# A change to a kernel

A Trainium2 kernel in raw Bass. Each change is traced through the code before it is run; then its result is given, and at the end why.

## The inputs

From the reference program:

~~~python
D_MODEL = 1024
BATCH = 1
SEQ = 256
DEPTH = 1
CONV_A_WIDTH = 512
CONV_A_K = 3
DN_HEADS = 8
DN_DK = 128
DN_DV = 128
DN_CONV_K = 5
CHUNK = 64
DN_QK = DN_HEADS * DN_DK
DN_VW = DN_HEADS * DN_DV
N_BRANCH = 2
D_FF = 2816
N_MOD = 9
EPS = 1e-6
SPLIT_SIZES = (
    CONV_A_WIDTH,
    CONV_A_WIDTH,
    CONV_A_WIDTH,
    2 * DN_QK + DN_VW,
    DN_VW,
    4 * DN_HEADS,
    N_BRANCH * D_MODEL,
)
IN_COLS = sum(SPLIT_SIZES)
SPLIT_OFFSETS = tuple(int(v) for v in np.cumsum(SPLIT_SIZES)[:-1])
DEPTH_2 = 2
N_MIXERS = 2
N_ATTN_LAYERS = (DEPTH_2 + 1) // 2
N_MLSTM_LAYERS = DEPTH_2 // 2
DA_HEADS = 8
DA_HEAD_DIM = 64
DA_V_DIM = 2 * DA_HEAD_DIM
DA_PROJ = 3 * DA_HEADS * 2 * DA_HEAD_DIM
Q_BLOCK = 128
REL_BUCKETS = 32
REL_MAX_DIST = 128
ML_HEADS = 4
ML_V_DIM = D_MODEL // ML_HEADS
ML_QK_DIM = ML_V_DIM // 2
ML_CHUNK = 64
CONV_WIDTH = 4
ML_QK_WIDTH = 2 * ML_HEADS * ML_QK_DIM
ML_V_WIDTH = ML_HEADS * ML_V_DIM
D_FF_2 = 4 * D_MODEL
_drawn_inputs = setup_inputs
def setup_inputs(seed=0):
    out = dict(first_inputs(seed))
    for name, value in second_inputs(seed + 1).items():
        if name != "x":
            out[name + "_2"] = value
    return out
def setup_inputs(seed=0):
    import zlib
    import numpy as np
    out = dict(_drawn_inputs(seed))
    spreads = {}
    factors = {'norm_ffn1': 4.169,
     'dn_norm': 8.0,
     'norm_ffn2': 7.014,
     'attn_lambda_q1_2': 8.0,
     'mlstm_norm_2': 2.844,
     'mlstm_b_i_2': 64.0,
     'mlstm_conv_b_2': 33.446,
     'mlstm_head_norm_2': 3.848}
    for name, (base, spread) in spreads.items():
        noise = np.random.default_rng([zlib.crc32(name.encode()), seed]).standard_normal(out[name].shape)
        drawn = base * np.exp(spread * noise) if base else spread * noise
        out[name] = __import__('jax').numpy.asarray(drawn.astype(out[name].dtype))
    for name, factor in factors.items():
        out[name] = (out[name] * factor).astype(out[name].dtype)
    return out
~~~

## The kernel

This version passes the check below. Parts that the changes do not touch are left out, as marked.

~~~python
from contextlib import ExitStack
import concourse.bass as bass
import numpy as np
from concourse import mybir
F32 = mybir.dt.float32
F32R = mybir.dt.float32r
ALU = mybir.AluOpType
ACT = mybir.ActivationFunctionType
AX = mybir.AxisListType
P = 128
S = 256
D = 1024
# ... lines 13 to 19 left out
CH = 64
HG = 4
# ... lines 22 to 40 left out
    same = (half[:, None] == half[None, :])
# ... lines 42 to 60 left out
    at, cols = {}, 0
    for k, v in parts.items():
        at[k] = (cols, v.shape[1])
# ... lines 64 to 78 left out
    after = np.where(k[None, :] >= q[:, None], 0.0, NEG)
# ... lines 80 to 83 left out
    at, cols = {}, 0
    for n, v in parts.items():
        at[n] = (cols, v.shape[1])
# ... lines 87 to 90 left out
        self.engine, self.sem, self.n = engine, sem, 0
# ... lines 92 to 97 left out
        self.engine, self.sem, self.n = engine, sem, {}
# ... lines 99 to 103 left out
        self.slab, self.slabs, self.loads, self.sums, self.key = {}, [], [], {}, []
        self.uses, self.due = [0, 0, 0, 0], []
        self.shared, self.seen = {}, {0: 0, 1: 0, 10: 0}
    def weight(self, key, w, k0, nk, col, wide=False):
# ... lines 108 to 127 left out
        self.sums[key] = (b, self.uses[at] if at else self.uses[0] // 2)
# ... lines 129 to 140 left out
    def bank(self, *key):
        return self.sums[key]
def make_plan(A):
# ... lines 144 to 154 left out
    def columns(name, w, n, col=0):
# ... lines 156 to 218 left out
    for part in range(2):
        for j in range(2):
            plan.weight(("ao", part, j), A["attn_w_out_2"][0], 4 * part, 4, 2 * j * SLAB, True)
            plan.group("ao", part, j, 0)
            plan.group("ao", part, j, 1)
# ... lines 224 to 262 left out
def build(nc, A, out):
# ... lines 264 to 272 left out
    with ctx:
# ... lines 274 to 333 left out
        ktm = at("ktm", [P, 2, HG, P], F32, dl)
        vtm = at("vtm", [P, 2, HG, P], F32, dl + 4 * KB)
        decb = at("decb", [P, 4, HG, CH], F32, dl + 8 * KB)
        dec = at("dec", [P, 4, HG, CH], F32, dl + 12 * KB)
        st = at("st", [P, 2, HG, P], F32, dl + 8 * KB)
        bmat = at("bmat", [P, 4, HG, CH], F32, dl + 16 * KB)
        tmpc = at("tmpc", [P, 4, HG, CH], F32, dl + 20 * KB)
        oacc = at("oacc", [P, 2, HG, P], F32, dl + 20 * KB)
# ... lines 342 to 344 left out
        rr = at("rr", [P, HG, P], F32, dl + 24 * KB)
        vn = at("vn", [P, HG, P], F32, dl + 26 * KB)
# ... lines 347 to 349 left out
        vns = at("vns", [P, HG, P], F32, dl + 32 * KB)
        t3 = at("t3", [P, HG, P], F32, dl + 36 * KB)
        t1 = at("t1", [P, HG, P], F32, dl + 38 * KB)
        zs = [at("zs0", [P, HG, S], F32, dl + 40 * KB), at("zs1", [P, HG, S], F32, 92 * KB)]
        attm = at("attm", [P, 4, HG, CH], F32, 88 * KB)
# ... lines 355 to 391 left out
        ytm = [at(f"ytm{i}", [P, 2, S], F32, big + (57 + 2 * i) * KB) for i in range(2)]
        def row_at(p):
            return arow[4 if p == 13 else p % 2 + (2 if p in (14, 15) else 0)]
        def cs2(name):
            a, n = C2_at[name]
            return cst2[:, a - 384:a - 384 + n]
        ps = [ctx.enter_context(nc.psum_tensor(f"ps{i}", [P, 512], F32)) for i in range(8)]
        def bank(i):
            return ps[i][:, :]
        def two(b):
            return bank(b).rearrange("p (k t) -> p k t", k=2)
        SEM = {}
        def s(name):
            if name not in SEM:
                SEM[name] = ctx.enter_context(nc.semaphore(name))
            return SEM[name]
        raw_loaded = [s(f"raw_loaded{r}") for r in range(SLOTS)]
        bank_free = {b: s(f"bank_free{b}") for b in (0, 1, 5, 6, 10, 13)}
# ... lines 410 to 415 left out
        TB, TX, TAB, TE, TG, TGN, TBN, TGS, TEG, TED, TES = range(11)
        TRK = TG
# ... lines 418 to 421 left out
        def pslice(ap, p):
            return ap[:, p * P:(p + 1) * P]
        def chunk(ap, c):
            o = (0, 2, 3, 1)[c] * CH
            return ap[:, o:o + CH]
        PAIR = [0, 1, 1, 0]
# ... lines 428 to 433 stand in the diff
            i = load_of[what]
            e.wait_ge(raw_loaded[i % SLOTS], 16 * (i // SLOTS) + 16)
            return i % SLOTS
        def raw_half(n, h):
            w, k0, nk, col, wide = plan.slabs[n]
            r = load_of[("weight", n)] % SLOTS
            if wide:
# ... lines 441 to 447 left out
        def low_ready(n, h):
            if h:
                return s("lo_ready1"), sum(raw_half(m, 1)[1] for m in range(n + 1))
            if by_pool(n):
                return s("lo_ready_pool"), by_gpsimd.index(n) + 1
            return s("lo_ready0"), by_vector.index(n) + 1
# ... lines 454 to 468 left out
        def _(sp):
            def load(i):
                kind, n = plan.loads[i]
                r = i % SLOTS
                if i >= SLOTS:
                    before, m = plan.loads[i - SLOTS]
                    if before == "ada":
                        p, a = divmod(m, 2)
                        if p in BY_VECTOR:
                            sp.wait_ge(s("row_sums"), 2 * BY_VECTOR.index(p) + a + 1)
                        else:
                            sp.wait_ge(s("ada_sums"), 2 * BY_TENSOR.index(p) + a + 1)
# ... lines 481 to 489 left out
                w, k0, nk, col, wide = plan.slabs[n]
                w = w.rearrange("(k p) n -> p k n", p=P)
                if wide:
# ... lines 493 to 496 left out
            for i in range(len(plan.loads)):
# ... lines 498 to 505 left out
                if 17 <= i < 21:
                    j, n = i - 17, ("a_log_fwd", "a_log_bwd", "dt_bias_fwd", "dt_bias_bwd")[i - 17]
                    sp.dma_start(abc[:, j, :], A[n].broadcast_to([P, HD])).then_inc(s("abc_in"), 16)
                if 21 <= i < 25:
                    j, n = i - 21, ("q1", "q2", "k1", "k2")[i - 21]
                    sp.dma_start(lamv[:, j, :], A[f"attn_lambda_{n}_2"].broadcast_to([P, 64])).then_inc(s("small_in"), 16)
# ... lines 512 to 519 left out
            for t in range(2):
                sp.wait_ge(s(f"y_ready{t}"), 2)
                cols = slice(t * 512, t * 512 + 512)
# ... lines 523 to 527 left out
        def _(pool):
            pool.memset(cpad, 0.0).then_inc(s("cpad_zero"), 1)
            for n in range(LAST + 1):
# ... lines 531 to 537 left out
                if plan.key[n][0] == "aqkv" and 4 <= AQKV.index(plan.key[n][1]) < 8:
                    if AQKV.index(plan.key[n][1]) == 4:
                        pool.wait_ge(s("first_rstd"), 1)
                    c = AQKV.index(plan.key[n][1]) - 4
# ... lines 542 to 548 left out
        def _(pe):
# ... lines 550 to 564 left out
            def mod_sums(p):
                if p in BY_VECTOR:
                    pe.wait_ge(s("row_sums"), 2 * BY_VECTOR.index(p) + 2)
# ... lines 568 to 575 left out
            def half(n, h, b, hl, first, last, ready=None, between={}):
                w, k0, nk, col, wide = plan.slabs[n]
                i = (2 * n + h) % HALVES
                sem, count = low_ready(n, h)
                ks = range(0, 4) if wide else kparts(nk)[h]
# ... lines 581 to 611 left out
            def u_ready(norm):
                return s("u_ready"), 8 * SPLIT.index(norm), 1
# ... lines 614 to 623 left out
            def squares(norm, tiles=(0, 1, 6, 7)):
                v = NORMS.index(norm)
# ... lines 626 to 744 left out
            def mixer():
# ... lines 746 to 768 left out
                follow.next("d_dp")
                columns("wb", 4, U, (s("yb_ready"), 0, 4))
                columns("wo", 4, (lambda k: mg_hl[:, k]), (s("mg_ready"), 0, 2), then="ffn2", pair=16)
            def gates():
                pe.wait_ge(s("wba_in"), 16)
                pe.wait_ge(s("uf_full"), 1)
                for p in range(2):
                    for side, rows in enumerate(SIDES):
# ... lines 777 to 794 left out
            def delta(hh, fill):
                H = [hh * HG + h for h in range(HG)]
                idn = cs("ident")
                if hh:
                    follow.next("d_dp")
                pe.wait_ge(s("silu_done"), 4 + 6 * hh)
                for p in range(2):
                    for h in range(HG):
                        for side in range(2):
# ... lines 804 to 806 left out
                            pe.matmul(bank(6)[SIDES[side], o:o + CH], kc, kc, start=True, stop=True)
                            mm = pe.matmul(bank(7)[SIDES[side], o:o + CH], kc, chunk(qkv[:, H[h], :], c),
# ... lines 809 to 817 left out
                follow.next("d_ap")
# ... lines 819 to 827 left out
                def over(rows, n):
                    return rows if n < 2 else SIDES[1 - SIDES.index(rows)]
                def pieces(b, left, right, into, out_of):
                    for q in range(2):
                        for h in range(HG):
                            for rows in SIDES:
                                for j in range(2):
# ... lines 835 to 839 left out
                                    if q == 1 and h == HG - 1 and rows == SIDES[1]:
# ... lines 841 to 843 left out
                follow.next("d_dp")
                for _ in range(2):
                    follow.next("d_ap")
                pieces(4, pcs, unit, stay, stay)
                fill("a5")
                follow.next("d_ap")
                pe.wait_ge(s("silu_done"), 6 + 6 * hh)
                turned(2, 2 * HD)
                follow.next("d_dp")
                for j in range(2):
                    follow.next("d_ap")
                for level in range(5):
                    if level:
                        for j in range(2):
                            follow.next("d_dp")
                    pieces(4, bmat, unit, over, stay)
                    if not level:
                        follow.next("d_dp")
                    pieces(6, amat, lambda rows, n, h: bmat[rows, n, h, :], over, stay)
                    fill(f"p{level}")
                    for j in range(2):
                        follow.next("d_ap")
                        follow.next("d_dp")
                    pieces(2, tmat, lambda rows, n, h: pcs[rows, n, h, :], stay, over)
                    fill(f"l{level}")
                for j in range(2):
                    follow.next("d_dp")
                for n in range(4):
                    p = PAIR[n]
                    fill(f"s{n}a")
                    if n:
                        for b, base in ((2, HD), (3, 0)):
                            follow.next("d_dp")
                            for h in range(HG):
                                for d in range(2):
                                    side = side_of(n, d)
                                    c = 3 - p if side else p
                                    mm = pe.matmul(bank(b)[SIDES[side], h * P:(h + 1) * P],
                                                   chunk(qkv[:, base + H[h], :], c), st[:, d, h, :],
                                                   start=True, stop=True)
# ... lines 884 to 908 stand in the diff
                    spread(1)
                fill("e")
                for p in range(2):
                    follow.next("d_dp")
                    for h in range(HG):
                        mm = pe.transpose(bank(2 + p)[:, h * P:(h + 1) * P], oacc[:, p, h, :], idn)
                    mm.then_inc(s("d_pd"), 1)
            def attention():
# ... lines 917 to 919 left out
                def scores(h):
# ... lines 921 to 923 left out
                    for blk, (o, n) in enumerate(((256, 128), (0, 256))):
                        for m in range(2):
                            r = slice(64 * m, 64 * m + 64)
# ... lines 927 to 959 left out
                def out_turned(part):
                    pe.wait_ge(s("a_on"), part + 1)
                    for h in range(4):
                        for t in range(2):
                            mm = pe.transpose(bank(OUT_BANKS[part][h // 2])[:, (h % 2) * S + t * P:(h % 2) * S + (t + 1) * P],
                                              otm[:, t, 4 * part + h, :], cs("ident"))
# ... lines 966 to 1023 left out
                for part in range(2):
                    for c in range(4):
                        b = open_bank("ao", part, c // 2, c % 2)
                        half(plan.slab[("ao", part, c // 2)], c % 2, b, lambda k: a_hl[k // 4][:, k % 4], True, True,
                             (s("a_ready"), 0, 2))
                        if part == 0:
# ... lines 1030 to 1155 left out
        def _(act):
            chain = Chain(act, s("act_order"))
            link = chain.link
            def split_hi(n, h):
# ... lines 1160 to 1167 left out
                act.copy(w_hi[t % HALVES][:, 0:k, :], src).then_inc(hi_ready, 1)
# ... lines 1169 to 1173 left out
            def low_out(key):
                b, before = plan.bank(*key)
                filled(key)
                for m in range(2):
                    op = act.copy(lowp[b != 10][:, m, :], two(b - 10 + m)[:, 1, :])
                op.then_inc(s(f"low_out{b}"), 1)
            def row_out(p):
                b, before = plan.bank("ada", p)
                act.wait_ge(s("ada_sums"), 2 * BY_TENSOR.index(p) + 2)
                if turn(p) >= 2:
                    act.wait_ge(s("mod_sums"), turn(p) - 1)
                act.copy(row_at(p), bank(b)).then_inc(bank_free[b], 1)
            def table(f):
                act.activation(act_mark, cc[:, 1:2], f)
            def norm(name):
                v = NORMS.index(name)
# ... lines 1190 to 1200 left out
            def shifted(name):
                first = 8 * SPLIT.index(name)
# ... lines 1203 to 1213 left out
            def fresh(name, key, c):
# ... lines 1215 to 1222 left out
                sl = slice(2 * c, 2 * c + 2)
# ... lines 1224 to 1229 left out
            def ffn(name, norm_name, then):
# ... lines 1231 to 1236 left out
                def mid(i):
                    act.wait_ge(s("mid_f"), MID[name] + i + 1)
                    act.copy(mid_hi[:, 2 * i:2 * i + 2, :], mt).then_inc(s("mid_hi_ready"), 1)
# ... lines 1240 to 1262 left out
            def evict(key, dst, f=None):
                b, _ = plan.bank(*key)
                filled(key)
                op = act.copy(dst, two(b)) if f is None else act.activation(dst, two(b), f)
# ... lines 1267 to 1301 left out
            link(act.copy(brow, bank(6)[0:8, 0:384]))
# ... lines 1303 to 1313 left out
            def take(kind, key, after):
                if kind == "qkv":
# ... lines 1316 to 1322 left out
                    act.copy(pad[n % 2][:, :, 2:2 + S], two(b))
# ... lines 1324 to 1329 left out
                elif kind == "b":
                    b, before = plan.bank(kind, key)
                    act.wait_ge(bank_free[b], before + 1)
                    sl = slice(2 * key, 2 * key + 2)
                    act.copy(ya_hl[:, sl, 0, :], yaf[:, sl, :]).then_inc(s("ya_hi_ready"), 1)
# ... lines 1335 to 1368 left out
            def mixer():
# ... lines 1370 to 1373 left out
                for i in range(HEADSTART):
                    next(pieces)
                    if i == 0:
                        act.wait_ge(s("u_ready"), 8 * SPLIT.index("mix") + 8)
# ... lines 1378 to 1382 left out
                    if i == 9:
                        act.wait_ge(s("brow_out"), 16)
                        act.dma_start(bias_dram, bias_row.broadcast_to([P, 8 * 384])).then_inc(s("bias_copies"), 16)
                    if i == 2:
                        row_out(13)
                    if i == 3:
                        act.wait_ge(s("ba_ps"), 1)
                        act.activation(tk(TB).rearrange("p (a b) -> p a b", a=2),
# ... lines 1391 to 1399 left out
                    if i == 7:
                        act.wait_ge(s("g_ps"), 1)
                        act.copy(tk(TGS), bank(4)[:, 0:32]).then_inc(s("gs_ready"), 1)
# ... lines 1403 to 1406 left out
                        act.activation(tk(TED), tk(TED), ACT.Exp).then_inc(s("eg_ready"), 1)
# ... lines 1408 to 1418 left out
                for j in range(4):
                    ahead(plan.slab[("wb", j)])
                    act.wait_ge(s("mg_f"), j + 1)
                    act.copy(mg_hi[:, 2 * j:2 * j + 2, :], yao[j // 2][:, 2 * (j % 2):2 * (j % 2) + 2, :])\
# ... lines 1423 to 1430 left out
            def heads_hi(c):
                act.copy(u_hi[:, 4 * c:4 * c + 4, :], qkv[:, 4 * c:4 * c + 4, :]).then_inc(s("yb_hi_ready"), 1)
            def delta(hh, fill):
                def b4(i):
                    return bank(i).rearrange("p (h c) -> p h c", h=HG)
                flat = lambda x: x.rearrange("q n h c -> q (n h c)")
                act.wait_ge(s("silu_done"), 4 + 6 * hh)
# ... lines 1438 to 1444 stand in the diff
                act.wait_ge(s("ssk_ready"), hh + 1)
                act.activation(tk(TE)[:, 0:8], tk(TX)[:, 16:24], ACT.Sqrt).then_inc(s("d_ad"), 1)
                fill("a1b")
                fill("a2")
                for j in range(2):
                    follow.next("d_pa")
                    act.copy(flat(amat[:, 2 * j:2 * j + 2]), bank(4 + j)).then_inc(s("d_ap"), 1)
                fill("a5")
                for p in range(2):
                    follow.next("d_pa")
                    op = act.copy(vtm[:, p, :, :], b4(2 + p))
                op.then_inc(s("d_ad"), 1)
                for level in range(5):
                    for j in range(2):
                        follow.next("d_pa")
                        act.copy(flat(tmat[:, 2 * j:2 * j + 2]), bank(4 + j)).then_inc(s("d_ap"), 1)
                    fill(f"p{level}")
                    fill(f"l{level}")
                for n in range(4):
                    fill(f"s{n}a")
                    if n:
                        follow.next("d_pa")
                        for h in range(HG):
                            e = tk(TEG).rearrange("q (n h) -> q n h", n=4)[:, n, hh * HG + h:hh * HG + h + 1]
                            op = act.activation(t3[:, h, :], bank(3)[:, h * P:(h + 1) * P], ACT.Copy, scale=e)
                        op.then_inc(s("d_ad"), 1)
                    fill(f"s{n}b")
                    follow.next("d_dp", (25 + 3 * hh, 4, 4, 4)[n])
                    act.copy(vn, b4(4)).then_inc(s("d_ap"), 1)
                    fill(f"s{n}c")
                if hh:
                    filled(("ga", 3))
                    heads_hi(0)
                fill("e0")
                follow.next("d_da")
                act.activation(tk(TE, 8), tk(TX, 8), ACT.Sqrt, bias=cc[:, 0:1], scale=1.0 / P).then_inc(s("d_ad"), 1)
                fill("e")
# ... lines 1482 to 1489 left out
            def mlp(name, norm_name, then):
                first = MID[name]
                def mid(j):
                    act.wait_ge(s("mid_f"), first + j + 1)
                    act.copy(mid_hi[:, 2 * j:2 * j + 2, :], (mt, mt2)[j % 2]).then_inc(s("mid_hi_ready"), 1)
# ... lines 1495 to 1507 left out
            def attention():
# ... lines 1509 to 1518 left out
                def values(g):
                    act.wait_ge(s("a_vT"), g + 1)
                    act.copy(vt2[:, :, 2 * g:2 * g + 2, :], bank(4).rearrange("p (t h c) -> p t h c", t=2, h=2))\
                        .then_inc(s("a_v"), 1)
                def turned(h):
# ... lines 1524 to 1526 left out
                    act.copy(aT[h % 4], bank(6)[:, 0:384]).then_inc(s("a_aT"), 1)
# ... lines 1528 to 1537 left out
                def roots(part):
                    act.wait_ge(s("a_o"), 4 * part + 4)
                    r = stat[:, 16:32].rearrange("p (t h) -> p t h", t=2)[:, :, 4 * part:4 * part + 4]
                    act.activation(r, r, ACT.Sqrt, bias=cc[:, 0:1], scale=1.0 / P).then_inc(s("a_rms"), 1)
                def high(part):
                    for b in range(2):
                        act.wait_ge(s("a_oT"), 2 * part + b + 1)
                        act.activation(a_hl[part][:, 2 * b:2 * b + 2, 0, :], two(OUT_BANKS[part][b]), ACT.Copy, scale=lam[:, 6:7])\
                            .then_inc(s("a_uhi"), 1)
                act.wait_ge(s("bias_copies"), 16)
                for part, o, n in ((tz[:, :, 0:S], P - 1, S), (tz[:, :, S:S + P], 2 * P - 1, P)):
                    act.dma_start(part, bass.AP(tensor=bias_dram.tensor, offset=o,
# ... lines 1550 to 1553 left out
                act.wait_ge(s("ss_ready"), NORMS.index("attn") + 1)
# ... lines 1555 to 1610 left out
            def mlstm():
# ... lines 1612 to 1619 left out
                def values(h):
                    act.wait_ge(s("m_vT"), h + 1)
                    act.copy(vt3[:, :, 2 * h:2 * h + 2, :], bank(7).rearrange("p (t m c) -> p t m c", t=2, m=2))\
# ... lines 1623 to 1646 left out
                def high(h):
                    act.wait_ge(s("m_uf"), h + 1)
                    act.copy(m_hl[0][:, 2 * h:2 * h + 2, :], uf[:, 2 * h:2 * h + 2, :]).then_inc(s("m_uhi"), 1)
# ... lines 1650 to 1663 left out
                act.copy(acol, bank(3)[:, 384:400].rearrange("p (t h) -> p t h", t=2)).then_inc(s("m_acol_in"), 1)
# ... lines 1665 to 1713 left out
        def _(dve):
            chain = Chain(dve, s("dve_order"))
            link = chain.link
            mul, add, sub = ALU.mult, ALU.add, ALU.subtract
# ... lines 1718 to 1731 left out
            def mod_out(p):
                b, before = plan.bank("mod", p)
                dve.wait_ge(s("mod_sums"), turn(p) + 1)
                dve.tensor_tensor(modc[:, 4 * p:4 * p + 4], bank(b)[:, 0:4], prm[:, B_ADA + 4 * p:B_ADA + 4 * p + 4], add)\
                    .then_inc(bank_free[b], 1)
                dve.wait_ge(bank_free[b], before + 1)
            def rows(p, a):
                done = 2 * BY_VECTOR.index(p) + a
# ... lines 1740 to 1745 left out
                for k in range(4):
                    x, c = raw4[r][:, k, :], cpad[:, 4 * a + k, 0:1]
                    op = (dve.scalar_tensor_tensor(row, x, c, row, mul, add) if a or k else
# ... lines 1749 to 1757 left out
            def summed(name, c):
                if c == 0 or c == 3 and name not in LATE[:-1]:
                    return
                dve.wait_ge(s("sq_ready"), 4 * NORMS.index(name) + c + 1)
# ... lines 1762 to 1775 left out
            def root(name):
                dve.wait_ge(s("rms_ready"), [n for n in NORMS if not n.startswith("mlp")].index(name) + 1)
                link(dve.reciprocal(rstd, rms))
            def low(name, c):
                dve.wait_ge(s("u_hi_ready"), 8 * SPLIT.index(name) + 2 * c + 2)
# ... lines 1781 to 1786 left out
            def shifted_low(name, k):
                dve.wait_ge(s("u_hi_ready"), 8 * SPLIT.index(name) + k + 1)
                dve.scalar_tensor_tensor(u_lo[:, k, :], uf[:, k, :], mod_at(MODS[name])[:, k:k + 1],
                                         u_hi[:, k, :].bitcast(F32), add, sub).then_inc(s("u_ready"), 1)
# ... lines 1791 to 1909 left out
            def take(kind, key, low):
# ... lines 1911 to 1923 left out
                elif kind == "v":
# ... lines 1925 to 1927 left out
                    sl = slice(2 * key, 2 * key + 2)
# ... lines 1929 to 1943 left out
            def conv(n, m):
                k = 8 * (n % 6 // 2) + HG * (n // 6) + 2 * (n % 2) + m
                y = cacc[n % 2][:, m, :]
                for t in (0, 1, 3, 4):
                    w = prm[:, CONV_DN + 24 * t + k:CONV_DN + 24 * t + k + 1]
                    x = pad[n % 2][:, m, t:t + S]
                    op = dve.scalar_tensor_tensor(y, x, w, y, mul, add)
# ... lines 1951 to 1954 left out
            def conv_a(t):
                for m in range(4):
                    w = prm[:, CONV_A + 4 * t + m:CONV_A + 4 * t + m + 1]
                    x = cv[:, m, t:t + S]
                    op = (dve.tensor_scalar(yaf[:, m, :], x, w, None, mul) if t == 0 else
                          dve.scalar_tensor_tensor(yaf[:, m, :], x, w, yaf[:, m, :], mul, add))
                link(op)
            def ya_low(j):
                sl = slice(2 * j, 2 * j + 2)
# ... lines 1964 to 2003 left out
            def mixer():
# ... lines 2005 to 2013 left out
                dve.tensor_reduce(lam[:, 0:2], lamv[:, 0:2, :], AX.X, add).then_inc(s("a_lam"), 1)
                pieces = fill_pieces(FIRST + FILL)
                for i in range(HEADSTART):
# ... lines 2017 to 2019 left out
                    if i == 4:
# ... lines 2021 to 2023 left out
                        link(dve.tensor_scalar(lam[:, 4:5], lam[:, 4:5], -LAMBDA_INIT, None, add))
                        link(dve.tensor_scalar(lam[:, 6:7], prm[:, SUBLN:SUBLN + 1], 1.0 - LAMBDA_INIT, None, mul))
                    if i == 7:
                        dve.wait_ge(s("gs_ready"), 1)
                        dve.wait_ge(s("eg_ready"), 1)
                        dve.tensor_tensor(tk(TED), bank(4)[:, 32:64], tk(TGS), sub).then_inc(s("dg_ready"), 1)
# ... lines 2030 to 2043 left out
                for j in range(4):
# ... lines 2045 to 2047 left out
                    sl = slice(2 * (j % 2), 2 * (j % 2) + 2)
# ... lines 2049 to 2051 left out
                    dve.tensor_tensor(x, x, mt, add).then_inc(s("mg_f"), 1)
# ... lines 2053 to 2061 left out
            def gates():
# ... lines 2063 to 2065 left out
                link(dve.tensor_tensor(v2(TX), bank(3)[:, 0:64].rearrange("p (a b) -> p a b", a=2)[:, :, 16:32],
                                       abc[:, None, 2:4, :].rearrange("p o a b -> p o (a b)").broadcast_to([P, 2, 16]), add))
                dve.scalar_tensor_tensor(tk(TAB), tk(TX), -1.0, tk(TX), mul, ALU.max).then_inc(s("sp_abs"), 1)
                dve.wait_ge(s("sp_ln"), 1)
                link(dve.scalar_tensor_tensor(tk(TX), tk(TX), 0.0, tk(TAB), ALU.max, add))
                link(dve.scalar_tensor_tensor(v2(TG), v2(TX), -1.0, tok[:, TE:TE + 1, 0:16].broadcast_to([P, 2, 16]),
                                              mul, mul))
                for src, dst in ((TG, TGN), (TB, TBN)):
                    for side, rows in enumerate(SIDES):
# ... lines 2075 to 2082 left out
            def wide(x, w):
                return x[:, :, None].broadcast_to([P, HG, w])
            def over(x, m):
                return x[:, None, :].broadcast_to([P, m, CH])
            def decay_rows(hh):
                dve.wait_ge(s("g_ready"), 1)
                for n in range(4):
                    op = dve.tensor_tensor(dec[:, n], wide(of(TGN, hh)[:, n], CH), over(cs("c01" if n < 2 else "c23"), HG), mul)
                op.then_inc(s("g_dp"), 1)
            def decay_logits(hh):
                dve.wait_ge(s("g_pd"), hh + 1)
                for n in range(4):
                    src = bank(2 + n // 2)[:, (n % 2) * S:(n % 2 + 1) * S].rearrange("q (h c) -> q h c", h=HG)
                    op = dve.tensor_tensor(dec[:, n], src, wide(of(TGS, hh)[:, n], CH), sub)
                link(op)
                for n in range(4):
                    op = dve.tensor_tensor(dec[:, n], dec[:, n], over(cs("neg01" if n < 2 else "neg23"), HG), add)
                op.then_inc(s("g_da"), 1)
            def heads_low(c):
                dve.wait_ge(s("yb_hi_ready"), c + 1)
                sl = slice(4 * c, 4 * c + 4)
                dve.tensor_tensor(u_lo[:, sl, :], qkv[:, sl, :], u_hi[:, sl, :].bitcast(F32), sub)\
                    .then_inc(s("yb_ready"), 1)
            def delta(hh, fill):
                hs = slice(hh * HG, hh * HG + HG)
                t4 = lambda r: of(r, hh)
# ... lines 2109 to 2113 left out
                link(dve.tensor_reduce(ssk, own, AX.X, add))
                dve.tensor_scalar(ssk, ssk, EPS, None, add).then_inc(s("ssk_ready"), 1)
# ... lines 2116 to 2118 left out
                dve.tensor_tensor(t4(TRK)[:, 0:2], t4(TBN)[:, 0:2], r2, mul)
                dve.tensor_tensor(t4(TRK)[:, 2], t4(TBN)[:, 2], r2[:, 1], mul)
                link(dve.tensor_tensor(t4(TRK)[:, 3], t4(TBN)[:, 3], r2[:, 0], mul))
                dve.wait_ge(s("g_ad"), hh + 1)
                for n in range(4):
                    op = dve.tensor_tensor(decb[:, n], dec[:, n], wide(t4(TRK)[:, n], CH), mul)
                link(op)
                def by_pair(b, n):
                    return bank(b).rearrange("q (p h c) -> q p h c", p=2, h=HG)[:, PAIR[n]]
                for n in range(4):
                    op = dve.tensor_tensor(pcs[:, n], by_pair(6, n), decb[:, n], mul)
                link(op)
                dve.memset(cc[:, 3:4], 0.0).then_inc(s("d_dp"), 1)
                lv = cs("levels").rearrange("q (l c) -> q l c", l=6)
                link(dve.tensor_tensor(flat(tmpc), flat(pcs), over(lv[:, 0], 4 * HG), mul))
                dve.tensor_tensor(flat(bmat), over(cs("identc"), 4 * HG), flat(tmpc), sub).then_inc(s("d_dp"), 1)
# ... lines 2135 to 2143 stand in the diff
                rs = tk(TE, 16)
                nk = rs[:, 0:8].rearrange("q (p h) -> q p h", p=2)
                link(dve.reciprocal(rs[:, 8:16], rs[:, 8:16]))
                link(dve.tensor_scalar(rs[:, 8:16], rs[:, 8:16], float(P) ** -0.5, None, mul))
                link(dve.tensor_tensor(tk(TX)[:, 8:16], rs[:, 8:16], rs[:, 8:16], mul))
                fill("a5")
                for level in range(5):
                    mask = lv[:, level + 1:level + 2, :].broadcast_to([P, 2 * HG, CH])
                    for j in range(2):
                        follow.next("d_pd")
                        dve.tensor_tensor(flat(pcs[:, 2 * j:2 * j + 2]), bank(6 + j).rearrange("q (m c) -> q m c", c=CH),
                                          mask, mul).then_inc(s("d_dp"), 1)
                    fill(f"p{level}")
                    for j in range(2):
                        follow.next("d_pd")
                        x = flat(bmat[:, 2 * j:2 * j + 2])
                        dve.tensor_tensor(x, x, bank(2 + j).rearrange("q (m c) -> q m c", c=CH), sub)\
                            .then_inc(s("d_dp"), 1)
                    if level == 4:
                        follow.next("d_ad")
                        dve.tensor_tensor(rr, vtm[:, PAIR[0]], wide(nk[:, PAIR[0]], P), mul).then_inc(s("d_dp"), 1)
                    fill(f"l{level}")
                def squared(p):
                    link(dve.tensor_tensor(osq[:, p], oacc[:, p], oacc[:, p], mul))
                    link(dve.tensor_reduce(tk(TX, 8)[:, HG * p:HG * p + HG], osq[:, p], AX.X, add))
                for n in range(4):
                    p = PAIR[n]
                    fill(f"s{n}a")
                    if n:
                        link(dve.tensor_tensor(t1, vtm[:, p], wide(nk[:, p], P), mul))
                        follow.next("d_pd")
                        for h in range(HG):
                            op = dve.scalar_tensor_tensor(rr[:, h, :], bank(2)[:, h * P:(h + 1) * P],
                                                          t4(TAB)[:, n, h:h + 1], t1[:, h, :], mul, add)
                        op.then_inc(s("d_dp"), 1)
                    fill(f"s{n}b")
                    if n == 3:
# ... lines 2181 to 2187 stand in the diff
                            for d in range(2):
                                es = tok[:, TES + side_of(n, d), :].rearrange("q (n h) -> q n h", n=4)[:, n, hs]
                                op = dve.tensor_tensor(st[:, d], st[:, d], wide(es, P), mul)
                            link(op)
                        follow.next("d_pd")
                        for d in range(2):
                            bd = bank(6 + d).rearrange("q (h c) -> q h c", h=HG)
                            op = (dve.tensor_tensor(st[:, d], st[:, d], bd, add) if n else dve.tensor_copy(st[:, d], bd))
                        op.then_inc(s("d_dp"), 1)
                    if n:
                        follow.next("d_ad")
                        if n >= 2:
                            link(dve.tensor_tensor(t3, t3, oacc[:, p], add))
                    follow.next("d_pd")
                    b5 = bank(5).rearrange("q (h c) -> q h c", h=HG)
                    op = dve.tensor_tensor(oacc[:, p], t3, b5, add) if n else dve.tensor_copy(oacc[:, p], b5)
                    if n < 3:
                        op.then_inc(s("d_dp"), 1)
                    else:
                        link(op)
                squared(0)
                dve.tensor_tensor(tk(TX, 8), tk(TX, 8), tk(TX)[:, 8:16], mul).then_inc(s("d_da"), 1)
                if hh:
                    heads_low(0)
                else:
# ... lines 2213 to 2220 left out
                for p in range(2):
                    dve.tensor_tensor(oacc[:, p], oacc[:, p], wide(tk(TE, 8)[:, HG * p:HG * p + HG], P), mul)\
                        .then_inc(s("d_dp"), 1)
# ... lines 2224 to 2233 left out
                op.then_inc(s("d_dp"), 1)
                if hh == 1:
                    dve.memset(cc[:, 3:4], 0.0).then_inc(s("d_da"), 1)
            def mlp(name, norm_name, then):
                def mid_low(j):
                    dve.wait_ge(s("mid_hi_ready"), MID[name] + j + 1)
                    sl = slice(2 * j, 2 * j + 2)
                    dve.tensor_tensor(mid_lo[:, sl, :], (mt, mt2)[j % 2], mid_hi[:, sl, :].bitcast(F32), sub)\
                        .then_inc(s("mid_ready"), 1)
                for j in range(16):
# ... lines 2244 to 2251 left out
                    if j == 1:
                        dve.wait_ge(s("ss_ready"), NORMS.index(norm_name) + 1)
                        link(dve.tensor_scalar(rms, bank(2)[:, 0:S], 1.0 / D, EPS, mul, add))
# ... lines 2255 to 2276 left out
            def evict(key, dst, r):
                b, _ = plan.bank(*key)
                filled(key)
                return dve.tensor_tensor(dst, two(b), r[:, None, :].broadcast_to([P, 2, S]), mul).then_inc(bank_free[b], 1)
            def attention():
# ... lines 2282 to 2285 left out
                dve.scalar_tensor_tensor(mt[:, 0, :], rms, EPS * D, bank(2)[:, S:2 * S], mul, add).then_inc(s("second_ss"), 1)
# ... lines 2287 to 2290 left out
                def scores(h):
# ... lines 2292 to 2295 left out
                    for m in range(2):
                        op = dve.scalar_tensor_tensor(x[:, m, :], bank(2 + m)[:, 0:384], 64 ** -0.5, tz[:, h, :], mul, add)
# ... lines 2298 to 2302 left out
                def combine(h):
# ... lines 2304 to 2311 left out
                    for blk, (o, n) in enumerate(((256, 128), (0, 256))):
                        op = dve.scalar_tensor_tensor(a[:, o:o + n], x[:, 1, o:o + n], r[:, 2 + blk:3 + blk], x[:, 0, o:o + n], mul, add)
                    op.then_inc(s("a_comb"), 1)
                def normed(part):
                    dve.wait_ge(s("a_rms"), part + 1)
                    r = stat[:, 16:32].rearrange("p (t h) -> p t h", t=2)[:, :, 4 * part:4 * part + 4]
                    link(dve.reciprocal(r, r))
                    for t in range(2):
                        x = otm[:, t, 4 * part:4 * part + 4, :]
                        op = dve.tensor_tensor(x, x, r[:, t, :, None].broadcast_to([P, 4, P]), mul)
                    op.then_inc(s("a_on"), 1)
                def lows(part):
                    for b in range(2):
                        dve.wait_ge(s("a_uhi"), 2 * part + b + 1)
                        x = a_hl[part][:, 2 * b:2 * b + 2]
                        dve.scalar_tensor_tensor(x[:, :, 1, :], two(OUT_BANKS[part][b]), lam[:, 6:7], x[:, :, 0, :].bitcast(F32), mul, sub)\
# ... lines 2328 to 2363 left out
                dve.tensor_tensor(wg2g, wg2, g2[:, :, None].broadcast_to([P, KD, 2 * ML_H]), mul)\
                    .then_inc(s("wg_ready"), 1)
                combine(6)
                def added(part, c, then):
                    dve.wait_ge(halves_done, 2 * plan.slab[("ao", part, c // 2)] + c % 2 + 1)
                    residual(("ao", part, c // 2, c % 2), c, then)
# ... lines 2370 to 2387 left out
            def mlstm():
                IG, X, T, LF, AR, CM, NCM, EM, ONE = range(9)
                row = lambda k: rows2[0:4, k, :]
                def take(i):
                    kind, j = MSLABS[i]
                    if kind == "mqk":
                        evict((kind, j), pad2[MSILU.index(j) % 2][:, :, 3:3 + S], rstd)
                    else:
                        evict((kind, j), vo[:, 2 * j:2 * j + 2, :], rstd)
                def conv2(e):
# ... lines 2398 to 2401 left out
                    for t in range(4):
                        for m in range(2):
                            c = CONV2 + 8 * t + 2 * MSILU[e] + m
                            w, x, y = prm[:, c:c + 1], pad2[e % 2][:, m, t:t + S], cac2[e % 2][:, m, :]
                            op = (dve.tensor_scalar(y, x, w, None, mul) if t == 0 else
                                  dve.scalar_tensor_tensor(y, x, w, y, mul, add))
# ... lines 2408 to 2410 left out
                def logits():
# ... lines 2412 to 2414 left out
                    dve.tensor_scalar(row(IG), row(IG), bif[:, 0:1], None, add)
                    link(dve.tensor_scalar(row(X), row(X), bif[:, 1:2], None, add))
                    dve.memset(row(ONE), 1.0)
                    dve.scalar_tensor_tensor(row(T), row(X), -1.0, row(X), mul, ALU.max).then_inc(s("m_x"), 1)
                def scans():
                    dve.wait_ge(s("m_ln"), 1)
                    link(dve.scalar_tensor_tensor(row(LF), row(X), 0.0, row(T), ALU.min, sub))
                    link(dve.tensor_tensor_scan(row(X), row(ONE), row(LF), 0.0, mul, add))
# ... lines 2423 to 2425 left out
                    dve.tensor_tensor(row(EM), row(X), row(CM), add).then_inc(s("m_m"), 1)
                def spread(h):
                    rowp, x = bank(2)[:, (h % 2) * S:(h % 2 + 1) * S], ex2[h % 2]
                    dve.wait_ge(s("m_row"), h // 2 + 1)
                    dve.tensor_tensor(x[:, 0:S], rowp, cs2("after"), add)
                    dve.tensor_tensor(x[:, S:S + P], rowp[:, P:S], cs2("after")[:, 0:P], add).then_inc(s("m_d"), 1)
# ... lines 2432 to 2438 left out
                def squared(g):
                    dve.wait_ge(s("m_em"), 1)
                    dve.wait_ge(s("m_ss"), 2 * g + 2)
                    sl = slice(4 * g, 4 * g + 4)
# ... lines 2443 to 2451 left out
                    dve.scalar_tensor_tensor(root2[:, sl], ss2[:, sl], 1.0 / 256, dsq2[:, sl], mul, add).then_inc(s("m_r2"), 1)
                def normed(g):
# ... lines 2454 to 2456 left out
                    for h in (2 * g, 2 * g + 1):
                        if h >= 2:
                            dve.wait_ge(s("m_T"), h - 1)
                        dve.tensor_tensor(ytm[h % 2], two(5 + h % 2),
                                          root2[:, 2 * h:2 * h + 2, None].broadcast_to([P, 2, S]), mul).then_inc(s("m_y"), 1)
# ... lines 2462 to 2469 left out
                def lows(h):
                    dve.wait_ge(s("m_uhi"), h + 1)
                    sl = slice(2 * h, 2 * h + 2)
# ... lines 2473 to 2564 left out
~~~

## The check

Each version is built for the chip and then run in the instruction-level simulator with its race detector on. The run must end, and the outputs must be finite and agree with the reference within bounds. A version can fail by a data race, a semaphore race, a deadlock, NaN or inf, wrong values, a read of memory that it has not written, or a refusal by the build. The simulator fills memory that was never written with NaN and refuses most reads of bytes that still belong to an earlier tile. The race detector takes semaphore waits and drains, with what follows from them, as order. Queue order serves between TensorE's matmuls and transposes, except in the row-tile case below; on another engine it does not order a compute instruction's write after an earlier compute instruction's read, whatever the distance. It also counts as data races, when nothing orders them, two engines on one PSUM bank and 32-partition quadrant, reads included; two matmuls from different row tiles of one tiling mode into one bank and quadrant; and two Pool instructions in which different Q7 cores both read or both write the same 16 partitions, the cores being counted from each operand's start partition. A wait on an engine's compute instruction covers its earlier compute instructions. Most reads of SBUF or PSUM bytes last written under another tensor's name are refused, padding included.

## Change 1, to the kernel above

~~~diff
--- before.py
+++ after.py
@@ -428,6 +428,9 @@
         SIDES = (slice(0, CH), slice(CH, P))
         def side_of(n, d):
             return d if n < 2 else 1 - d
+        def crossed(h, rows):
+            return SIDES[1 - SIDES.index(rows)] if h >= HG // 2 else rows
+        QUARTERS = [(h, rows) for g in range(HG // 2) for rows in SIDES for h in (g, g + HG // 2)]
         def kparts(nk):
             return (range(0, min(4, nk)), range(4, nk))
         def arrived(e, what):
@@ -884,25 +887,24 @@
                             mm.then_inc(s("d_pd" if b == 2 else "d_pa"), 1)
                     fill(f"s{n}b")
                     follow.next("d_dp")
-                    for h in range(HG):
-                        for rows in SIDES:
-                            mm = pe.matmul(bank(4)[rows, h * P:(h + 1) * P], bmat[rows, n, h, :], rr[rows, h, :],
-                                           start=True, stop=True)
+                    for h, rows in QUARTERS:
+                        mm = pe.matmul(bank(4)[crossed(h, rows), h * P:(h + 1) * P], bmat[rows, n, h, :], rr[rows, h, :],
+                                       start=True, stop=True)
                     mm.then_inc(s("d_pd"), 1)
                     fill(f"s{n}c")
                     follow.next("d_dp")
                     if n < 3:
                         for h in range(HG):
                             for d in range(2):
-                                rows = SIDES[side_of(n, d)]
+                                rows = crossed(h, SIDES[side_of(n, d)])
                                 mm = pe.matmul(bank(6 + d)[:, h * P:(h + 1) * P], ktm[rows, p, h, :], vns[rows, h, :],
                                                start=True, stop=True)
                         mm.then_inc(s("d_pd"), 1)
                     follow.next("d_ap")
-                    for h in range(HG):
-                        for rows in SIDES:
-                            mm = pe.matmul(bank(5)[rows, h * P:(h + 1) * P], attm[rows, n, h, :], vn[rows, h, :],
-                                           start=True, stop=True)
+                    for h, rows in QUARTERS:
+                        x = crossed(h, rows)
+                        mm = pe.matmul(bank(5)[rows, h * P:(h + 1) * P], attm[x, n, h, :], vn[x, h, :],
+                                       start=True, stop=True)
                     mm.then_inc(s("d_pd"), 1)
                 fill("e0")
                 if hh == 0:
@@ -1438,7 +1440,10 @@
                 act.activation(sqq, qkv[:, hh * HG:hh * HG + HG, :], ACT.Square).then_inc(s("d_ap"), 1)
                 for p in range(2):
                     follow.next("d_pa")
-                    act.copy(ktm[:, p, :, :], b4(4 + p)).then_inc(s("d_ap"), 1)
+                    act.copy(ktm[:, p, 0:2, :], b4(4 + p)[:, 0:2, :])
+                    for rows in SIDES:
+                        op = act.copy(ktm[crossed(2, rows), p, 2:4, :], b4(4 + p)[rows, 2:4, :])
+                    op.then_inc(s("d_ap"), 1)
                 fill("a1")
                 follow.next("d_pa")
                 act.activation(tk(TE)[:, 8:16], bank(2)[:, 8:16], ACT.Sqrt, bias=cc[:, 0:1]).then_inc(s("d_ap"), 1)
@@ -2135,9 +2140,13 @@
                 fill("a1")
                 fill("a1b")
                 for n in range(4):
-                    op = dve.tensor_tensor(attm[:, n], by_pair(7, n), decb[:, n], mul)
+                    dve.tensor_tensor(attm[:, n, 0:2], by_pair(7, n)[:, 0:2], decb[:, n, 0:2], mul)
+                    for rows in SIDES:
+                        op = dve.tensor_tensor(attm[crossed(2, rows), n, 2:4], by_pair(7, n)[rows, 2:4], decb[rows, n, 2:4], mul)
                 op.then_inc(s("d_dp"), 1)
-                dve.tensor_tensor(t4(TED), t4(TED), t4(TRK), mul)
+                dve.tensor_tensor(t4(TB)[:, :, 0:2], t4(TED)[:, :, 0:2], t4(TRK)[:, :, 0:2], mul)
+                for rows in SIDES:
+                    dve.tensor_tensor(t4(TB)[crossed(2, rows), :, 2:4], t4(TED)[rows, :, 2:4], t4(TRK)[rows, :, 2:4], mul)
                 link(dve.tensor_scalar(t4(TAB), t4(TEG), -1.0, None, mul))
                 fill("a2")
                 follow.next("d_ad")
@@ -2181,7 +2190,7 @@
                         squared(1)
                     follow.next("d_pd")
                     b4 = bank(4).rearrange("q (h c) -> q h c", h=HG)
-                    dve.tensor_tensor(vns, b4, wide(t4(TED)[:, n], P), mul).then_inc(s("d_dp"), 1)
+                    dve.tensor_tensor(vns, b4, wide(t4(TB)[:, n], P), mul).then_inc(s("d_dp"), 1)
                     fill(f"s{n}c")
                     if n < 3:
                         if n:
~~~

### Trace

1. The hunks, in order.
   - Hunk 1 adds `crossed(h, rows)`, which swaps the 64-partition half for h >= 2, and the list `QUARTERS`.
   - Hunk 2 (TensorE, `delta`) changes three groups. The bank 4 output goes to `crossed(h, rows)`. The bank 6/7 operands `ktm` and `vns` come from a crossed half. The bank 5 operands `attm` and `vn` come from `x = crossed(h, rows)`. The semaphores `d_pd`, `d_dp` and `d_ap` keep their counts.
   - Hunk 3 (ScalarE) splits the `ktm` copy from bank 4+p into three copies, with one `d_ap` increment.
   - Hunk 4 (VectorE) splits the `attm` product and writes the `TED*TRK` product into `t4(TB)`, half of it crossed.
   - Hunk 5 (VectorE) makes `vns` scale by `t4(TB)[:, n]`.

2. Unrolling `QUARTERS` with HG = 4: g runs over 0 and 1, rows over lo (0:64) and hi (64:128), and h over (g, g+2). The order is (0,lo), (2,lo), (0,hi), (2,hi), (1,lo), (3,lo), (1,hi), (3,hi). These are eight distinct pairs, so every head and half is covered once.

3. Are the ScalarE copies of hunk 3 legal and counted? `act.copy(ktm[:, p, 0:2, :], b4(4 + p)[:, 0:2, :])` has both sides [128, 2, 128]. For rows = lo the next copy reads PSUM partitions 0:64 and writes `ktm` partitions 64:128, both sides [64, 2, 128]. For rows = hi it is the reverse. All starts are 0 or 64, and dim 0 alone carries the partitions. The increment stands on the last of the three, and a wait on it covers the earlier ones. The `d_ap` total is still one per p. All of `ktm[:, p]` is written: heads 0,1 straight, heads 2,3 in both halves. This closes.

4. Is `attm` completely written and correctly placed? For each n, heads 0:2 are written on 128 partitions. For rows = lo, `attm[64:128, n, 2:4]` takes `by_pair(7, n)[0:64, 2:4]` times `decb[0:64, n, 2:4]`. For rows = hi it is the other way. There is one PSUM input and one SBUF input, so the rule on two PSUM inputs is kept, and the pair of SBUF inputs in different quadrants does not arise. The last write, n = 3 with rows = hi, carries `d_dp`, so the count stays. This closes.

5. Who writes `t4(TB)` before hunk 5 reads it? The new products write columns 0:2 on all partitions and 2:4 on both halves, from `TED` and `TRK` in one half each. The two SBUF inputs share a start quadrant. The following `link(dve.tensor_scalar(tk...TAB...))` comes after them on VectorE, and a wait on it covers the earlier products.
   Are old `TB` values still wanted? `TBN` is made from `TB` in `gates`, and `delta` uses `t4(TBN)` in `TRK`. The slice written is that of head half hh only. No printed line in `delta` reads `TB` for another purpose. The lines of `gates` that make `TBN` are partly left out, but they precede `delta`'s `TRK`, which needs their result. Nothing printed fails here.

6. Do the values match by head? Head 0, rows lo: bank 4 lo, then `vn` lo and `vns` lo, against `ktm` lo and `attm` lo. Head 2, rows lo: `bmat` lo times `rr` lo goes to bank 4 hi. `vn` and `vns` then hold it at hi, `vns` scaled by `TB` hi, which came from `TED*TRK` lo. The state product for a lo side reads `ktm[hi]` and `vns[hi]`. The bank 5 product reads `attm[hi]` and `vn[hi]` and writes `bank(5)[lo]`. The arithmetic is consistent, so the layout gives no wrong value by itself.

7. Which row tile and column tile does each bank 4 matmul use? The row tile follows the operand's SBUF partitions, and the column tile follows the PSUM partitions. Before the change, `bmat[rows]` went to `bank(4)[rows]`: row tile 0 to quadrants 0,1 and row tile 64 to quadrants 2,3. No quadrant met two row tiles. After the change:
   - (0,lo): row tile 0, output quadrants 0,1.
   - (2,lo): row tile 0, output quadrants 2,3.
   - (0,hi): row tile 64, output quadrants 2,3.
   - (2,hi): row tile 64, output quadrants 0,1.

   The second and third matmuls are neighbours. Both are 64 by 64 tiles and both write bank 4, quadrants 2,3, from different row tiles. Their columns differ: 256:384 against 0:128.

8. Does different column space, or queue order, save the pair of step 7? The Trainium skill's PSUM page states that different row tiles may not access the same PSUM bank at the same time and that software must synchronise them. It reports that two writes from different row tiles of one tiling mode into one bank and quadrant raise the collision error. The guard unit there is bank by quadrant, not address, so disjoint columns do not help. For ordering, the check takes queue order between TensorE's matmuls and transposes, except between different row tiles of one tiling mode in one bank and quadrant. Within the loop `for h, rows in QUARTERS:` there is no wait and no increment. The only `then_inc(s("d_pd"), 1)` follows the loop. The pair is left unordered.

9. Does the order in `QUARTERS` at least put a wait between row tiles further on? (2,hi) with row tile 64 writes quadrants 0,1, and so does (1,lo) with row tile 0 right after it. (3,lo) and (1,hi) meet again in quadrants 2,3. Every trip n = 0..3 repeats this for hh = 0 and hh = 1.

10. The state group: n = 0, d = 0 gives side 0. For h = 0,1 the operands are rows lo; for h = 2,3 `crossed` makes them hi. All write `bank(6)[:, ...]`, 128 partitions. So (h=1, d=0) on row tile 0 and (h=2, d=0) on row tile 64 share bank 6 and all quadrants, with only (h=1, d=1) on bank 7 between them and no wait. Before the change, bank 6+d took a single row tile for a given n. The same fault appears, mirrored, in bank 7. At n = 2 the sides swap and the clash remains.

11. The bank 5 group: (0,lo) has x = lo, so row tile 0 writes quadrants 0,1. (2,lo) has x = hi, so row tile 64 writes quadrants 0,1. These are the first two matmuls of the group, adjacent, with no wait between. The clash is the same.

12. Does other printed code mix row tiles in a bank, which would contradict this reading? In `pieces`, `over` flips only for n >= 2. `bank(6 + j)` is evicted beside `pcs[:, 2*j:2*j+2]`, so each bank holds either straight or flipped outputs, and one row tile per quadrant. Some of the loop body is left out. This fits the rule.

13. Weighing. Hunks 3 to 5 close in the printed lines, and the semaphore counts are unchanged. The row-tile clashes do not depend on a schedule, since nothing in any of the three loops orders them. The first met is in bank 4 at n = 0 of the first head half: (2,lo) against (0,hi). The run should be stopped by the detector with a PSUM conflict between two matmuls, before any value is compared.

Verdict before the run: it fails with a data race (chance of passing: 4 in 100).

### Result

The version failed with a data race.

~~~text
PsumBankConflict: PSUM bank conflict (core 0): PE WRITE(ps4) and the earlier PE WRITE(ps4) both use PSUM bank 4, partitions 64-95, and nothing orders them: the earlier instruction is PE instruction #2523 and engine PE is only synchronized with PE instructions through #2497. PSUM collision: two Tensor Engine matmuls from different row tiles (stationary operands at SBUF partitions 0 and 64, tiling mode 64x64) write the same PSUM bank quadrant (partitions 64-127 and 64-127) without ordering. The PE array runs different row tiles of one tiling mode concurrently; on trn2 this is NRT error 1004 (PSUM_COLLISION) at 4 or more fp32 columns per matmul and silently wrong sums at 1-2 columns.
Prior Instruction I-4884 :  PE Matmult out=[dt.float32@ps4_set+33024:[[512, 64], [1, 128]]] in=[dt.float32@rr_121_set+256:[[512, 64], [1, 128]], dt.float32@bmat_115_set+128:[[1024, 64], [1, 64]]] start_tensor_calc=True stop_tensor_calc=True tile_size=(64, 64) tile_position=(0, 64) 
Current Instruction I-4885 :  PE Matmult out=[dt.float32@ps4_set+32768:[[512, 64], [1, 128]]] in=[dt.float32@rr_121_set+32768:[[512, 64], [1, 128]], dt.float32@bmat_115_set+65536:[[1024, 64], [1, 64]]] start_tensor_calc=True stop_tensor_calc=True tile_size=(64, 64) tile_position=(64, 64) 
~~~

## Trying a fix

Steps 7 and 8 found this fault: I-4884 (ps4 column byte 1024, tile position (0, 64)) is their (2,lo), I-4885 (tile position (64, 64)) their (0,hi). Steps 10 and 11 name the same slip in banks 6/7 and 5. With no wait or drain added inside a group, each row tile in that group needs its own bank per quadrant.

~~~diff
--- before.py
+++ after.py
@@ -889,5 +889,5 @@
                     follow.next("d_dp")
                     for h, rows in QUARTERS:
-                        mm = pe.matmul(bank(4)[crossed(h, rows), h * P:(h + 1) * P], bmat[rows, n, h, :], rr[rows, h, :],
+                        mm = pe.matmul(bank(2 if h >= HG // 2 else 4)[crossed(h, rows), h * P:(h + 1) * P], bmat[rows, n, h, :], rr[rows, h, :],
                                        start=True, stop=True)
                     mm.then_inc(s("d_pd"), 1)
@@ -898,5 +898,5 @@
                             for d in range(2):
                                 rows = crossed(h, SIDES[side_of(n, d)])
-                                mm = pe.matmul(bank(6 + d)[:, h * P:(h + 1) * P], ktm[rows, p, h, :], vns[rows, h, :],
+                                mm = pe.matmul(bank(7 - d if h >= HG // 2 else 6 + d)[:, h * P:(h + 1) * P], ktm[rows, p, h, :], vns[rows, h, :],
                                                start=True, stop=True)
                         mm.then_inc(s("d_pd"), 1)
@@ -904,5 +904,5 @@
                     for h, rows in QUARTERS:
                         x = crossed(h, rows)
-                        mm = pe.matmul(bank(5)[rows, h * P:(h + 1) * P], attm[x, n, h, :], vn[x, h, :],
+                        mm = pe.matmul(bank(4 if h >= HG // 2 else 5)[rows, h * P:(h + 1) * P], attm[x, n, h, :], vn[x, h, :],
                                        start=True, stop=True)
                     mm.then_inc(s("d_pd"), 1)
@@ -1476,5 +1476,6 @@
                     fill(f"s{n}b")
                     follow.next("d_dp", (25 + 3 * hh, 4, 4, 4)[n])
-                    act.copy(vn, b4(4)).then_inc(s("d_ap"), 1)
+                    act.copy(vn[:, 0:2, :], b4(4)[:, 0:2, :])
+                    act.copy(vn[:, 2:4, :], b4(2)[:, 2:4, :]).then_inc(s("d_ap"), 1)
                     fill(f"s{n}c")
                 if hh:
@@ -2190,6 +2191,8 @@
                         squared(1)
                     follow.next("d_pd")
-                    b4 = bank(4).rearrange("q (h c) -> q h c", h=HG)
-                    dve.tensor_tensor(vns, b4, wide(t4(TB)[:, n], P), mul).then_inc(s("d_dp"), 1)
+                    for g, b in ((slice(0, 2), 4), (slice(2, 4), 2)):
+                        src = bank(b).rearrange("q (h c) -> q h c", h=HG)[:, g]
+                        op = dve.tensor_tensor(vns[:, g], src, t4(TB)[:, n, g, None].broadcast_to([P, 2, P]), mul)
+                    op.then_inc(s("d_dp"), 1)
                     fill(f"s{n}c")
                     if n < 3:
@@ -2201,6 +2204,7 @@
                         follow.next("d_pd")
                         for d in range(2):
-                            bd = bank(6 + d).rearrange("q (h c) -> q h c", h=HG)
-                            op = (dve.tensor_tensor(st[:, d], st[:, d], bd, add) if n else dve.tensor_copy(st[:, d], bd))
+                            for g, b in ((slice(0, 2), 6 + d), (slice(2, 4), 7 - d)):
+                                x, bd = st[:, d, g], bank(b).rearrange("q (h c) -> q h c", h=HG)[:, g]
+                                op = (dve.tensor_tensor(x, x, bd, add) if n else dve.tensor_copy(x, bd))
                         op.then_inc(s("d_dp"), 1)
                     if n:
@@ -2209,6 +2213,7 @@
                             link(dve.tensor_tensor(t3, t3, oacc[:, p], add))
                     follow.next("d_pd")
-                    b5 = bank(5).rearrange("q (h c) -> q h c", h=HG)
-                    op = dve.tensor_tensor(oacc[:, p], t3, b5, add) if n else dve.tensor_copy(oacc[:, p], b5)
+                    for g, b in ((slice(0, 2), 5), (slice(2, 4), 4)):
+                        x, src = oacc[:, p, g], bank(b).rearrange("q (h c) -> q h c", h=HG)[:, g]
+                        op = dve.tensor_tensor(x, t3[:, g], src, add) if n else dve.tensor_copy(x, src)
                     if n < 3:
                         op.then_inc(s("d_dp"), 1)
~~~

In each of the three groups every bank and quadrant now meets one row tile, and the crossed layout stays. Bank 2 is free once rr is made; bank 4 is free for outputs once vn and vns are made, and PE waits for both. Increment counts are unchanged. The remaining risks are a left-out fill or spread line that uses bank 2 or 4 in that window, and a fault in the crossed copies that this one hid. Both seem small. Chance of passing: 82 in 100.

The patched version passed the check.

The run confirms that the bank conflict is gone and that bank 2 and the second use of bank 4 clash with nothing in the check; the patched version was not run on a chip. The patch cures the fault: row tiles are separated by bank, with no wait added and the crossed layout kept. It gives up single reads for `vn`, `vns`, `st` and `oacc`, now split by head pair. The bank 6/7 and bank 5 edits were not tested alone.

## Why change 1 failed

The rule comes from the message and from the Trainium skill's PSUM page: two matmuls from different row tiles of one tiling mode may not write one bank and quadrant unordered, whatever their columns. Before the change, the bank 4 and bank 5 products took each half to its own half, and each state bank had one row tile per trip.

A chip would be harmed too: the skill page reports error 1004 at this width. This kernel on a chip was not run.

The trace in hindsight. The trace's forecast was right. Step 7 decided it by naming the pair and its quadrants, and step 8 supplied the rule and the missing order. The message confirms the pair, its adjacency and the 64 by 64 tiles.

One quotation is false. Step 5 has "`link(dve.tensor_scalar(tk...TAB...))`"; the line reads `t4(TAB), t4(TEG)`. Its conclusion is unaffected.

The further clashes of steps 10 and 11, in banks 6/7 and bank 5, follow from the code. The failing run stopped before showing them, and the patched version has neither. It keeps hunks 3 and 4 and the `TB` product, so its pass also settles steps 3 to 6 for the check. Steps 5 and 12 rested partly on left-out lines, as both say.

To carry over. When a change moves the operands or the output of matmuls that use part of the array's rows, list for each PSUM bank and quadrant which row tiles write it. Two different row tiles of one tiling mode there need an order that waits for the earlier matmul's completion, even in disjoint columns; queue order does not give it.
